# A change to a kernel

A Trainium2 kernel in Tile. Each change is traced through the code before it is run; then its result is given, and at the end why.

## The reference

~~~python
import math
import jax, jax.numpy as jnp
from jax import lax
import numpy as np
D_MODEL = 1024
BATCH = 1
SEQ = 256
DEPTH = 2
N_META = 16
N_MIXERS = 2
POOL_WINDOWS = (2, 4, 8, 16)
N_POOL_GROUPS = len(POOL_WINDOWS)
POOL_GROUP = D_MODEL // N_POOL_GROUPS
DIFF_HEAD_DIM = 64
DIFF_HEADS = D_MODEL // (2 * DIFF_HEAD_DIM)
D_FF = 256 * ((8 * D_MODEL // 3 + 255) // 256)
Q_BLOCK = 128
EPS = 1e-6
N_POOL_LAYERS = (DEPTH + 1) // 2
N_ATTN_LAYERS = DEPTH // 2
kernel_name = 'hybrid_pool_diffattn_macaron'
def rmsnorm(x, g):
    xf = x.astype(jnp.float32)
    y = xf * lax.rsqrt(jnp.mean(xf * xf, axis=-1, keepdims=True) + EPS)
    return (y * g.astype(jnp.float32)).astype(x.dtype)
def swiglu(h, w1, w3, w2):
    return (jax.nn.silu(h @ w1) * (h @ w3)) @ w2
def lambda_init_fn(layer_idx):
    return 0.8 - 0.6 * math.exp(-0.3 * layer_idx)
def causal_multiscale_pool(h, w, b, scale):
    bsz, L, D = h.shape
    hf = h.astype(jnp.float32)
    cs = jnp.pad(jnp.cumsum(hf, axis=1), ((0, 0), (1, 0), (0, 0)))
    hg = hf.reshape(bsz, L, N_POOL_GROUPS, POOL_GROUP)
    csg = cs.reshape(bsz, L + 1, N_POOL_GROUPS, POOL_GROUP)
    t = jnp.arange(L)
    pooled = []
    for g, win in enumerate(POOL_WINDOWS):
        lo = jnp.maximum(t + 1 - win, 0)
        cnt = (t + 1 - lo).astype(jnp.float32)
        pooled.append((csg[:, 1:, g] - csg[:, lo, g]) / cnt[None, :, None])
    pooled = jnp.stack(pooled, axis=2)
    diff = (pooled - hg).astype(h.dtype)
    y = jnp.einsum('blgc,gcd->blgd', diff, w) + b
    return y.reshape(bsz, L, D) * scale
def diff_attention(h, w_qkv, w_o, lq1, lk1, lq2, lk2, subln_g, lambda_init):
    bsz, L, D = h.shape
    H, d = DIFF_HEADS, DIFF_HEAD_DIM
    q, k, v = jnp.split(h @ w_qkv, 3, axis=-1)
    q = q.reshape(bsz, L, H, 2, d)
    k = k.reshape(bsz, L, H, 2, d)
    v = v.reshape(bsz, L, H, 2 * d)
    lam = (jnp.exp(jnp.sum(lq1.astype(jnp.float32) * lk1.astype(jnp.float32)))
           - jnp.exp(jnp.sum(lq2.astype(jnp.float32) * lk2.astype(jnp.float32)))
           + lambda_init)
    n_blk = -(-L // Q_BLOCK)
    Lp = n_blk * Q_BLOCK
    qb = jnp.pad(q, ((0, 0), (0, Lp - L), (0, 0), (0, 0), (0, 0)))
    qb = qb.reshape(bsz, n_blk, Q_BLOCK, H, 2, d).transpose(1, 0, 2, 3, 4, 5)
    key_pos = jnp.arange(L)
    neg = jnp.finfo(jnp.float32).min
    def block(args):
        qi, i = args
        s = jnp.einsum('bqhcd,bkhcd->bhcqk', qi, k).astype(jnp.float32) * (d ** -0.5)
        qpos = i * Q_BLOCK + jnp.arange(Q_BLOCK)
        mask = key_pos[None, :] <= qpos[:, None]
        p = jax.nn.softmax(jnp.where(mask, s, neg), axis=-1)
        a = p[:, :, 0] - lam * p[:, :, 1]
        return jnp.einsum('bhqk,bkhe->bqhe', a.astype(v.dtype), v)
    o = lax.map(block, (qb, jnp.arange(n_blk)))
    o = o.transpose(1, 0, 2, 3, 4).reshape(bsz, Lp, H, 2 * d)[:, :L]
    o = rmsnorm(o, subln_g) * (1.0 - lambda_init)
    return o.reshape(bsz, L, H * 2 * d) @ w_o
def setup_inputs(seed: int = 0) -> dict:
    key = jax.random.key(seed)
    ks = jax.random.split(key, 20)
    f32 = jnp.float32
    nrm = lambda k, s, sc: jax.random.normal(k, s, f32) * sc
    gain = lambda k, s: 1.0 + 0.02 * jax.random.normal(k, s, f32)
    NP, NA = N_POOL_LAYERS, N_ATTN_LAYERS
    return {
        'x': jax.random.normal(ks[0], (BATCH, SEQ, D_MODEL), f32),
        'meta_tokens': nrm(ks[1], (N_META, D_MODEL), 1.0),
        'ffn_norm_pre': gain(ks[2], (DEPTH, 2, D_MODEL)),
        'ffn_norm_post': gain(ks[3], (DEPTH, 2, D_MODEL)),
        'ffn_w1': nrm(ks[4], (DEPTH, 2, D_MODEL, D_FF), D_MODEL ** -0.5),
        'ffn_w3': nrm(ks[5], (DEPTH, 2, D_MODEL, D_FF), D_MODEL ** -0.5),
        'ffn_w2': nrm(ks[6], (DEPTH, 2, D_FF, D_MODEL), D_FF ** -0.5),
        'mix_norm_pre': gain(ks[7], (DEPTH, D_MODEL)),
        'mix_norm_post': gain(ks[8], (DEPTH, D_MODEL)),
        'pool_w': nrm(ks[9], (NP, N_POOL_GROUPS, POOL_GROUP, POOL_GROUP), POOL_GROUP ** -0.5),
        'pool_b': nrm(ks[10], (NP, N_POOL_GROUPS, POOL_GROUP), 0.01),
        'pool_scale': 1.0 + 0.1 * jax.random.normal(ks[11], (NP, D_MODEL), f32),
        'attn_w_qkv': nrm(ks[12], (NA, D_MODEL, 3 * D_MODEL), D_MODEL ** -0.5),
        'attn_w_o': nrm(ks[13], (NA, D_MODEL, D_MODEL), D_MODEL ** -0.5),
        'attn_lambda_q1': nrm(ks[14], (NA, DIFF_HEAD_DIM), 0.1),
        'attn_lambda_k1': nrm(ks[15], (NA, DIFF_HEAD_DIM), 0.1),
        'attn_lambda_q2': nrm(ks[16], (NA, DIFF_HEAD_DIM), 0.1),
        'attn_lambda_k2': nrm(ks[17], (NA, DIFF_HEAD_DIM), 0.1),
        'attn_subln': gain(ks[18], (NA, 2 * DIFF_HEAD_DIM)),
    }
def reference(x, meta_tokens, ffn_norm_pre, ffn_norm_post, ffn_w1, ffn_w3, ffn_w2,
              mix_norm_pre, mix_norm_post, pool_w, pool_b, pool_scale,
              attn_w_qkv, attn_w_o, attn_lambda_q1, attn_lambda_k1, attn_lambda_q2,
              attn_lambda_k2, attn_subln):
    bsz = x.shape[0]
    meta = jnp.broadcast_to(meta_tokens[None].astype(x.dtype), (bsz, N_META, x.shape[-1]))
    h = jnp.concatenate([meta, x], axis=1)
    for i in range(DEPTH):
        f = swiglu(rmsnorm(h, ffn_norm_pre[i, 0]), ffn_w1[i, 0], ffn_w3[i, 0], ffn_w2[i, 0])
        h = h + 0.5 * rmsnorm(f, ffn_norm_post[i, 0])
        hn = rmsnorm(h, mix_norm_pre[i])
        j = i // N_MIXERS
        if i % N_MIXERS == 0:
            m = causal_multiscale_pool(hn, pool_w[j], pool_b[j], pool_scale[j])
        else:
            m = diff_attention(hn, attn_w_qkv[j], attn_w_o[j], attn_lambda_q1[j],
                               attn_lambda_k1[j], attn_lambda_q2[j], attn_lambda_k2[j],
                               attn_subln[j], lambda_init_fn(i))
        h = h + rmsnorm(m, mix_norm_post[i])
        f = swiglu(rmsnorm(h, ffn_norm_pre[i, 1]), ffn_w1[i, 1], ffn_w3[i, 1], ffn_w2[i, 1])
        h = h + 0.5 * rmsnorm(f, ffn_norm_post[i, 1])
    return h[:, N_META:]
_drawn_inputs = setup_inputs
def setup_inputs(seed=0):
    import zlib
    import numpy as np
    out = dict(_drawn_inputs(seed))
    spreads = {}
    factors = {'ffn_norm_post': 3.119,
     'attn_lambda_q1': 200.0,
     'attn_subln': 200.0,
     'mix_norm_pre': 3.01,
     'mix_norm_post': 3.499}
    for name, (base, spread) in spreads.items():
        noise = np.random.default_rng([zlib.crc32(name.encode()), seed]).standard_normal(out[name].shape)
        drawn = base * np.exp(spread * noise) if base else spread * noise
        out[name] = __import__('jax').numpy.asarray(drawn.astype(out[name].dtype))
    for name, factor in factors.items():
        out[name] = (out[name] * factor).astype(out[name].dtype)
    return out
~~~

## The kernel

This version passes the check below. Parts that the changes do not touch are left out, as marked.

~~~python
import math
from contextlib import ExitStack
import concourse.bass as bass
import concourse.tile as tile
from concourse import mybir
from concourse._compat import with_exitstack
from concourse.masks import make_identity
F32 = mybir.dt.float32
F32R = mybir.dt.float32r
AF = mybir.ActivationFunctionType
ALU = mybir.AluOpType
ENG = mybir.EngineType
PSUM = bass.MemoryType.PSUM
P = 128
D = 1024
NK = D // P
NMETA = 16
SEQ = 256
L = NMETA + SEQ
FF = 2816
NB = FF // P
H = 8
HD = 64
EPS = 1e-6
WINDOWS = (2, 4, 8, 16)
NEG = -3.0e38
LAMBDA_INIT = 0.8 - 0.6 * math.exp(-0.3)
UNIT = 1024
W2_CUT = (8, 7, 7)
RAW_BUFS = 6
WT_BUFS = 8
SLACK = 1
EARLY = 3
AHEAD = 1
WARM = 3
ROT = 0
REFILL_POOL = (6, 7)
REFILL = [[0, 0, 0, 0, 1, 1, 2, 2]] * 5
C_FPRE, C_FPOST, C_MPRE, C_MPOST, C_PB, C_PS, C_SUB = 0, 32, 64, 80, 96, 104, 112
C_ALL = 113
class Weights:
    def __init__(self, nc, raw_pool, pool, units):
        self.nc, self.raw_pool, self.pool, self.units = nc, raw_pool, pool, units
        self.raws, self.parts = {}, {}
        self.loaded = self.highs = self.done = self.used = 0
    def _load(self):
        u = self.loaded
        src, n = self.units[u][:2]
        self.raws[u] = self.raw_pool.tile([P, UNIT], F32, tag="raw", name="raw")
        self.nc.sync.dma_start(out=self.raws[u][:, :n], in_=src)
        self.loaded += 1
    def load_ahead(self, upto=10 ** 9):
        while self.loaded < min(len(self.units), self.done + RAW_BUFS, upto):
            self._load()
    def _high(self):
        u = self.highs
        if u == len(self.units):
            return
        self.load_ahead()
        n = self.units[u][1]
        self.highs += 1
        if len(self.units[u]) > 2:
            self.nc.scalar.copy(out=self.units[u][2], in_=self.raws[u][:, :n])
            return
        hi = self.pool.tile([P, UNIT], F32R, tag="whi", name="whi", bufs=WT_BUFS + 1)
        self.nc.scalar.copy(out=hi[:, :n], in_=self.raws[u][:, :n])
        self.parts[u] = [hi, None]
    def split(self, count=1):
        for _ in range(count):
# ... lines 70 to 78 left out
            lo = self.pool.tile([P, UNIT], F32R, tag="wlo", name="wlo")
# ... lines 80 to 83 left out
    def take(self):
        while len(self.units[self.used]) > 2:
            self.used += 1
        u = self.used
        while self.done <= u:
            self.split()
        self.used += 1
        return self.parts.pop(u)
    def refill(self, limit=1, held=0):
        self.split(max(0, min(limit, self.used - held + WT_BUFS - SLACK - self.done)))
@with_exitstack
def trunk(ctx, tc, ht, w13a, w13b, w2t, w2n, wqkva, wqkv, wo, wp, vec, lamv, mask, band, fix, gpost, out):
    nc = tc.nc
    ctx.enter_context(tc.manual_schedule(engines={ENG.PE, ENG.Activation, ENG.DVE, ENG.SP}))
    const = ctx.enter_context(tc.tile_pool(name="const", bufs=1))
    act = ctx.enter_context(tc.tile_pool(name="act", bufs=1))
    raw_pool = ctx.enter_context(tc.tile_pool(name="raw", bufs=RAW_BUFS))
    wt = ctx.enter_context(tc.tile_pool(name="wt", bufs=WT_BUFS))
    tmp = ctx.enter_context(tc.tile_pool(name="tmp", bufs=2))
    units = []
    early = ExitStack()
    bands = early.enter_context(tc.tile_pool(name="bands", bufs=1, side="right")).tile([P, 4, 672], F32R, name="bands")
    def up_units(i, b):
        return [(w13b[i, b - 3, c], 1024) for c in range(2)]
    def ffn_units(i):
        units.extend((w13a[i, k], 768) for k in range(NK))
        for b in range(3, NB):
            units.extend(up_units(i, b))
            if i == 0 and b % 4 == 0 and b < 20:
                units.append((band[:, b // 4 - 1], 672, bands[:, b // 4 - 1]))
        for j in range(NK):
            at = 0
            for m in W2_CUT:
                units.append((w2t[i, j, :, at * P:(at + m) * P], m * P))
                at += m
# ... lines 119 to 131 left out
    h = [act.tile([P, L], F32, name=f"h{j}", tag=f"h{j}") for j in range(NK)]
    vt = const.tile([P, C_ALL], F32, name="vt")
# ... lines 134 to 137 left out
    ones = const.tile([P, P], F32, name="ones")
    nc.gpsimd.memset(ones, -0.5 / D)
    ones_e = const.tile([P, P], F32, name="ones_e")
    nc.gpsimd.memset(ones_e, -0.5 / P)
    eps_c = const.tile([P, 1], F32, name="eps_c")
    nc.gpsimd.memset(eps_c, EPS)
    zero_c = const.tile([P, 1], F32, name="zero_c")
    nc.gpsimd.memset(zero_c, 0.0)
    ident = const.tile([P, P], F32, name="ident")
    make_identity(nc, ident)
    dummy = const.tile([P, 1], F32, name="dummy")
    nc.scalar.activation(out=dummy, in_=eps_c, func=AF.Abs_reciprocal_sqrt)
    half = const.tile([P, 32], F32, name="half")
    pbs = const.tile([P, NK], F32, name="pbs")
    psg = const.tile([P, NK], F32, name="psg")
    subg = const.tile([P, 1], F32, name="subg")
    pbg = const.tile([P, NK], F32, name="pbg")
    fix_t = const.tile([P, 4, NMETA], F32, name="fix_t")
    nc.gpsimd.dma_start(out=fix_t, in_=fix)
    def mm3(out_ap, a, b, start, stop):
        nc.tensor.matmul(out_ap, lhsT=a[0], rhs=b[0], start=start, stop=False)
        nc.tensor.matmul(out_ap, lhsT=a[1], rhs=b[0], start=False, stop=False)
        nc.tensor.matmul(out_ap, lhsT=a[0], rhs=b[1], start=False, stop=stop)
    def wcol(parts, c, n=P):
        return parts[0][:, c:c + n], parts[1][:, c:c + n]
    def xcol(x, lo, hi):
        return x[0][:, lo:hi], x[1][:, lo:hi]
    def warm(bank, operand, count, n=256):
        idle = bank()
        for _ in range(count):
            nc.tensor.matmul(idle[:, :n], lhsT=operand[:, 0:P], rhs=operand[:, 0:n], start=True, stop=True)
    def newton(out, y, s, n, off):
        t = tmp.tile([P, L], F32, tag="nt", name="nt", bufs=1)[:, :n]
        nc.vector.tensor_tensor(t, y, y, ALU.mult)
        nc.vector.scalar_tensor_tensor(t, s, off, t, ALU.add, ALU.mult)
        nc.vector.scalar_tensor_tensor(out, t, 1.5, y, ALU.add, ALU.mult)
    def rsqrt_table(s, n, eps, tag, width=L):
        y = tmp.tile([P, width], F32, tag=f"ny{tag}", name="ny", bufs=1)[:, :n]
        nc.scalar.activation(out=y, in_=s, func=AF.Abs_reciprocal_sqrt, scale=-2.0, bias=eps_c if eps else zero_c)
        return y
    def rsqrt(s, n, eps, tag, width=L, ahead=None):
        y = rsqrt_table(s, n, eps, tag, width)
        if ahead is not None:
            table(ahead, y[:, 0:1])
        newton(y, y, s, n, -0.5 * EPS if eps else 0.0)
        return y
    def table(func, src):
        nc.scalar.activation(out=dummy, in_=src, func=func)
    class Residual:
        def __init__(self, post, gcol):
            self.post, self.g = post, gcol
            self.n = post.n if post else L
            self.sq = [None] * NK
            self.x = [None] * NK
            self.hi = [None] * NK
        def begin(self):
            n = self.n
            for j, (a, b) in enumerate(self.post.ab):
                t = tmp.tile([P, L], F32, tag="rt", name="rt")
                nc.vector.tensor_tensor(t[:, :n], b[:, :n], self.post.y, ALU.mult)
                self.hi[j] = act.tile([P, L], F32R, tag=f"xhi{j}", name="xhi")
                nc.vector.tensor_tensor(self.hi[j][:, :n], a[:, :n], t[:, :n], ALU.add)
            self.post.refine()
            self.product(0)
        def product(self, j):
            n = self.n
            t = tmp.tile([P, L], F32, tag="rt", name="rt")
            nc.vector.tensor_tensor(t[:, :n], self.post.bt[j][:, :n], self.post.r[:, :n], ALU.mult)
            self.t = t
        def tile(self, j):
            n, g = self.n, vt[:, self.g + j:self.g + j + 1]
            hj = h[j][:, :n]
            nc.vector.tensor_tensor(hj, hj, self.t[:, :n], ALU.add)
            hi = self.hi[j]
            if hi is None:
                hi = act.tile([P, L], F32R, tag=f"xhi{j}", name="xhi")
                nc.scalar.mul(out=hi[:, :n], in_=hj, mul=g)
            sq = tmp.tile([P, L], F32, tag="rsq", name="rsq", bufs=3)
            nc.scalar.activation(out=sq[:, :n], in_=hj, func=AF.Square)
            self.sq[j] = sq
            if j < NK - 1:
                self.product(j + 1)
            if j:
                self.square(j - 1)
            lo = act.tile([P, L], F32R, tag=f"xlo{j}", name="xlo")
            nc.vector.scalar_tensor_tensor(lo[:, :n], hj, g, hi[:, :n].bitcast(F32), ALU.mult, ALU.subtract)
            if j == NK - 1:
                self.square(j)
            self.x[j] = (hi, lo)
        def square(self, j):
            n = self.n
            if j == 0:
                return
            acc = tmp.tile([P, L], F32, tag="acc", name="acc")
            prev = self.sq[0] if j == 1 else self.acc
            nc.vector.tensor_tensor(acc[:, :n], prev[:, :n], self.sq[j][:, :n], ALU.add)
            self.acc = acc
    class Start(Residual):
        def begin(self):
            pass
        def tile(self, j):
            hi = act.tile([P, L], F32R, tag=f"xhi{j}", name="xhi")
            lo = act.tile([P, L], F32R, tag=f"xlo{j}", name="xlo")
            g = vt[:, self.g + j:self.g + j + 1]
            nc.scalar.mul(out=hi, in_=h[j], mul=g)
            nc.vector.scalar_tensor_tensor(lo, h[j], g, hi.bitcast(F32), ALU.mult, ALU.subtract)
            sq = tmp.tile([P, L], F32, tag="rsq", name="rsq", bufs=3)
            nc.scalar.activation(out=sq, in_=h[j], func=AF.Square)
            self.sq[j] = sq
            self.x[j] = (hi, lo)
            self.square(j)
    class Post:
        def __init__(self, n, gains, next_gain, ahead=AHEAD):
            self.n, self.gains, self.next, self.ahead, self.acc = n, gains, next_gain, ahead, None
            self.ab = []
            self.bt = [None] * NK
            self.sq = [None] * NK
        def first(self, j):
            if j >= self.ahead:
                return
            n, g = self.n, vt[:, self.next + j:self.next + j + 1]
            a = act.tile([P, L], F32, tag=f"xlo{j}", name="a")
            b = act.tile([P, L], F32, tag=f"xhi{j}", name="b")
            nc.scalar.mul(out=a[:, :n], in_=h[j][:, :n], mul=g)
            nc.scalar.mul(out=b[:, :n], in_=self.bt[j][:, :n], mul=g)
            self.ab.append((a, b))
        def scaled(self, j, y, bias=None):
            self.bt[j] = act.tile([P, L], F32, tag=f"bt{j}", name="bt")
            o, g = self.bt[j][:, :self.n], self.gains[:, j:j + 1]
            if bias is None:
                nc.scalar.mul(out=o, in_=y, mul=g)
            else:
                nc.scalar.activation(out=o, in_=y, func=AF.Identity, scale=g, bias=bias)
        def squared(self, j, y, scale=1.0, bias=0.0, add=True):
            n = self.n
            sq = tmp.tile([P, L], F32, tag="sq", name="sq", bufs=3)
            nc.scalar.activation(out=sq[:, :n], in_=y, func=AF.Square, scale=scale, bias=bias)
            self.sq[j] = sq
            if add and j < NK - 1:
                self.add(j)
        def add(self, j):
            n, sq = self.n, self.sq[j]
            if self.acc is None:
                self.acc = sq
            else:
                acc = tmp.tile([P, L], F32, tag="pacc", name="pacc")
                nc.vector.tensor_tensor(acc[:, :n], self.acc[:, :n], sq[:, :n], ALU.add)
                self.acc = acc
        def rms(self, bank, eps):
            n = self.n
            s = bank()
            nc.tensor.matmul(s[:, :n], lhsT=ones, rhs=self.acc[:, :n], start=True, stop=False)
            nc.tensor.matmul(s[:, :n], lhsT=ones, rhs=self.sq[NK - 1][:, :n], start=False, stop=True)
            self.s, self.off = s[:, :n], -0.5 * EPS if eps else 0.0
            self.y = rsqrt_table(self.s, n, eps, "r1")
        def refine(self):
            self.r = tmp.tile([P, L], F32, tag="r1", name="r1", bufs=1)
            newton(self.r[:, :self.n], self.y, self.s, self.n, self.off)
    def first_blocks(res, us, spans, sums, refill):
        parts = {}
        def go(k, pairs, start=False, stop=False):
            for a, x in pairs:
                for q, n in enumerate(spans):
                    nc.tensor.matmul(us[q][:, :n], lhsT=parts[k][a][:, q * P:(q + 1) * P], rhs=x[:, :n],
                                     start=start, stop=stop)
                start = False
        res.begin()
        ahead = sum(x is not None for x in res.hi)
        for k in range(ahead):
            parts[k] = w.take()
            go(k, [(0, res.hi[k]), (1, res.hi[k])], start=k == 0)
        for k in range(NK):
            res.tile(k)
            hi, lo = res.x[k]
            if k >= ahead:
                parts[k] = w.take()
                go(k, [(0, hi)], start=k == 0)
                if k == NK - 1:
                    sums()
                go(k, [(1, hi)])
            go(k, [(0, lo)], stop=k == NK - 1)
            w.refill(refill[k])
    class Gate:
        def __init__(self, n, r2, pool, per_block):
            self.n, self.r2, self.pool, self.per_block = n, r2, pool, per_block
            self.parts = {}
        def scale(self, u1):
            a = tmp.tile([P, L], F32, tag="ua", name="ua", bufs=3)
            nc.vector.tensor_tensor(a[:, :self.n], u1[:, :self.n], self.r2[:, :self.n], ALU.mult)
            return a
        def silu(self, a):
            self.s = a
            nc.scalar.activation(out=a[:, :self.n], in_=a[:, :self.n], func=AF.Silu)
            return a
        def product(self, b, s, u3):
            n, name = self.n, f"{b}" if self.per_block else ""
            bufs = 1 if self.per_block else 5
            nc.vector.tensor_tensor(s[:, :n], u3[:, :n], s[:, :n], ALU.mult)
            hi = self.pool.tile([P, n], F32R, tag="ghi" + name, name="ghi", bufs=bufs)
            lo = self.pool.tile([P, n], F32R, tag="glo" + name, name="glo", bufs=bufs)
            nc.scalar.copy(out=hi, in_=s[:, :n])
            self.parts[b] = (hi, lo)
            self.left = (lo, s, hi)
        def low(self):
            lo, s, hi = self.left
            nc.vector.tensor_tensor(lo, s[:, :self.n], hi.bitcast(F32), ALU.subtract)
        def group(self, us):
            ss = [self.silu(self.scale(us[2 * b])) for b in range(3)]
            left = []
            for b in range(3):
                self.product(b, ss[b], us[2 * b + 1])
                left.append(self.left)
            w.refill(1)
            for self.left in left:
                self.low()
            w.refill(1)
    def ffn(i, res, ps, post):
        n = L
        def bank():
            return ps.tile([P, 512], F32, tag="bank", name="bank")
        with tc.tile_pool(name=f"ffn{i}", bufs=1, reuse_waits="tile") as gp:
            us = [bank() for _ in range(6)]
            s2 = bank()
            first_blocks(res, us, [n] * 6,
                         lambda: nc.tensor.matmul(s2[:, :n], lhsT=ones, rhs=res.acc, start=True, stop=True), REFILL[i])
            r2 = rsqrt(s2[:, :n], n, True, "r2", ahead=AF.Silu)
            post.acc = tmp.tile([P, L], F32, tag="pacc", name="pacc")
            nc.vector.tensor_scalar(post.acc, s2[:, :n], -0.5 * EPS, -2.0 * EPS * D / P, ALU.add, ALU.mult)
            gate = Gate(n, r2, gp, True)
            gate.group(us)
            for b in range(3, NB):
                u1, u3 = bank(), bank()
                for c, u in enumerate((u1, u3)):
                    parts = w.take()
                    for k in range(NK):
                        mm3(u[:, :n], wcol(parts, k * P), res.x[k], k == 0, k == NK - 1)
                    if c == 0:
                        s = gate.silu(gate.scale(u1))
                        w.refill(2)
                    else:
                        gate.product(b, s, u3)
                        w.refill(1)
                        gate.low()
            table(AF.Abs_reciprocal_sqrt, gate.s[:, 0:1])
            for j in range(NK):
                y = bank()
                b = 0
                for q, m in enumerate(W2_CUT):
                    parts = w.take()
                    for o in range(m):
                        mm3(y[:, :n], wcol(parts, o * P), gate.parts[b], b == 0, b == NB - 1)
                        b += 1
                    if j < NK - 1 or q == 0:
                        w.refill(2)
                post.squared(j, y[:, :n])
                if j < NK - 1:
                    post.scaled(j, y[:, :n])
                    post.first(j)
            post.rms(bank, False)
            post.scaled(NK - 1, y[:, :n])
    def pool_mix(res, ps, post):
        def bank():
            return ps.tile([P, 512], F32, tag="bank", name="bank")
        tok = ((0, P), (P, 2 * P), (2 * P, L))
        rows = (P, P, NMETA)
        z = [[bank() for _ in rows] for _ in range(2)]
        sums = bank()[:, 0:3]
        idle = bank()
        nc.vector.memset(sums, 0.0)
        res.begin()
        def inner(g, kc):
            for ti, m in enumerate(rows):
                x = xcol(res.x[2 * g + kc], *tok[ti])
                mm3(z[g // 2][ti][:m, (g % 2) * 256:(g % 2 + 1) * 256], x,
                    wcol(parts, ((g % 2) * 2 + kc) * 256, 256), kc == 0, kc == 1)
        for j in range(NK):
            res.tile(j)
            if j % 4 == 0:
                parts = w.take()
            inner(j // 2, 0) if j % 2 == 0 else None
            if j == NK - 1:
                for ti, m in enumerate(rows):
                    nc.tensor.matmul(sums[:m, ti:ti + 1], lhsT=res.acc[:, tok[ti][0]:tok[ti][1]], rhs=ones[:, 0:1],
                                     start=True, stop=True)
            inner(j // 2, 1) if j % 2 else None
            warm(lambda: idle, parts[0], WARM)
        r2 = rsqrt(sums, 3, True, "rc", 3)
        warm(lambda: idle, parts[0], 24)
        with tc.tile_pool(name="poolw", bufs=1, reuse_waits="tile") as pw:
            zs = []
            for q in range(2):
                row = []
                for ti, m in enumerate(rows):
                    zhi = pw.tile([P, 512], F32R, tag=f"zhi{q}{ti}", name="zhi")
                    zlo = pw.tile([P, 512], F32R, tag=f"zlo{q}{ti}", name="zlo")
# ... lines 433 to 463 left out
    def attention(res, ap, mask_t, nlam, lam, bank_of):
        lam_t, lp, ls = lam
        def bank():
            return bank_of[0]()
        o_parts = [None] * H
        st = {}
        def evac_q(hh, q):
            qf = ap.tile([P, SEQ], F32, tag="qf", name="qf", bufs=3)
            nc.vector.tensor_tensor(qf, q[:, :SEQ], st["r2"][:, :SEQ], ALU.mult)
            st[hh] = {"q": qf}
        def evac_k(hh, k):
            kf = ap.tile([P, L], F32, tag="kf", name="kf", bufs=3)
            nc.vector.tensor_tensor(kf[:, NMETA:], k[:, :SEQ], st["r2"][:, :SEQ], ALU.mult)
            nc.vector.tensor_tensor(kf[:, :NMETA], k[:, SEQ:L], st["r2"][:, SEQ:L], ALU.mult)
            st[hh]["k"] = kf
        def evac_v(hh, v):
            vf = ap.tile([P, L], F32, tag="vf", name="vf", bufs=3)
            nc.scalar.copy(out=vf, in_=v[:, :L])
            st[hh]["v"] = vf
        def scores(hh):
            qf, kf = st[hh]["q"], st[hh]["k"]
            out_s = []
            for c in range(2):
                rows = slice(c * HD, (c + 1) * HD)
                b = bank()
                nc.tensor.matmul(b[:, 0:144], lhsT=qf[rows, :P], rhs=kf[rows, :144], start=True, stop=True)
                nc.tensor.matmul(b[:, 144:144 + L], lhsT=qf[rows, P:], rhs=kf[rows, :], start=True, stop=True)
                out_s.append(b)
            return out_s
        def vtrans(hh):
            vf = st[hh]["v"]
            b = bank()
            nc.tensor.transpose(b[:, 0:P], vf[:, 0:P], ident)
            nc.tensor.transpose(b[:, P:2 * P], vf[:, P:2 * P], ident)
            nc.tensor.transpose(b[:16, 2 * P:3 * P], vf[:, 2 * P:L], ident)
            vh = ap.tile([P, 3 * P], F32, tag="vh", name="vh", bufs=3)
            rc = st["rc"]
            for c, m in ((0, P), (1, P), (2, 16)):
                nc.scalar.mul(out=vh[:m, c * P:(c + 1) * P], in_=b[:m, c * P:(c + 1) * P], mul=rc[:m, c:c + 1])
            st[hh]["vh"] = vh
        def softmax_max(hh, sb):
            mx = ap.tile([P, 4], F32, tag="mx", name="mx")
            es = []
            for c in range(2):
                for i, (s, m, n) in enumerate(((sb[c][:, 0:144], mask_t[:, 128:L], 144), (sb[c][:, 144:144 + L], mask_t, L))):
                    t = ap.tile([P, n], F32, tag=f"sc{c}{i}", name="sc")
                    nc.vector.tensor_tensor_reduce(out=t, in0=s, in1=m, scale=1.0, scalar=NEG, op0=ALU.add, op1=ALU.max,
                                                   accum_out=mx[:, 2 * c + i:2 * c + i + 1])
                    es.append(t)
            nc.vector.tensor_scalar(mx, mx, -(HD ** -0.5), None, ALU.mult)
            st[hh]["es"] = (es, mx)
        def softmax_exp(hh):
            es, mx = st[hh]["es"]
            sm = ap.tile([P, 4], F32, tag="sm", name="sm")
            for q in range(4):
                nc.scalar.activation(out=es[q], in_=es[q], func=AF.Exp, scale=HD ** -0.5, bias=mx[:, q:q + 1],
                                     accum_out=sm[:, q:q + 1])
            st[hh]["sm"] = sm
        def softmax_mix(hh):
            es, sm = st[hh]["es"][0], st[hh]["sm"]
            nc.vector.reciprocal(sm, sm)
            at = []
            for i in range(2):
                nc.vector.tensor_scalar(es[2 + i], es[2 + i], sm[:, 2 + i:3 + i], nlam, ALU.mult, ALU.mult)
            for i, n in ((0, 144), (1, L)):
                a = ap.tile([P, n], F32, tag=f"a{i}", name="a", bufs=3)
                nc.vector.scalar_tensor_tensor(a, es[i], sm[:, i:i + 1], es[2 + i], ALU.mult, ALU.add)
                at.append(a)
            st[hh]["a"] = at
        def atrans(hh):
            a0, a1 = st[hh]["a"]
            b1, b2 = bank(), bank()
            nc.tensor.transpose(b1[:, 0:P], a0[:, 16:144], ident)
            nc.tensor.transpose(b1[:, P:2 * P], a1[:, 16:144], ident)
            nc.tensor.transpose(b1[:, 2 * P:3 * P], a1[:, 144:272], ident)
            nc.tensor.transpose(b2[:16, 0:P], a0[:, 0:16], ident)
            nc.tensor.transpose(b2[:16, P:2 * P], a1[:, 0:16], ident)
            at = ap.tile([P, 3 * P], F32, tag="at", name="at")
            am = ap.tile([16, 2 * P], F32, tag="am", name="am")
            nc.scalar.copy(out=at, in_=b1[:, 0:3 * P])
            nc.scalar.copy(out=am, in_=b2[:16, 0:2 * P])
            st[hh]["at"] = (at, am)
        def mix(hh):
            vh = st[hh]["vh"]
            at, am = st[hh]["at"]
            o = bank()
            nc.tensor.matmul(o[:, 0:256], lhsT=vh[:, 0:P], rhs=at[:, 0:256], start=True, stop=False)
            nc.tensor.matmul(o[:, P:256], lhsT=vh[:, P:2 * P], rhs=at[:, 256:384], start=False, stop=False)
            nc.tensor.matmul(o[:, 0:256], lhsT=vh[:16, 2 * P:3 * P], rhs=am, start=False, stop=True)
            sq = ap.tile([P, SEQ], F32, tag="osq", name="osq")
            nc.scalar.activation(out=sq, in_=o[:, :SEQ], func=AF.Square)
            st[hh]["o"] = (o, sq)
        def norm(hh):
            n = SEQ
            o, sq = st[hh]["o"]
            s = bank()
            nc.tensor.matmul(s[:, :n], lhsT=ones_e, rhs=sq, start=True, stop=True)
            y = ap.tile([P, SEQ], F32, tag="oy", name="oy")
            nc.scalar.activation(out=y, in_=s[:, :n], func=AF.Ln, scale=-2.0, bias=eps_c)
            nc.scalar.activation(out=y, in_=y, func=AF.Exp, scale=-0.5)
            st[hh]["n"] = (s, y)
        def scale_o(hh):
            n = SEQ
            o = st[hh]["o"][0]
            s, y = st[hh]["n"]
            newton(y, y, s[:, :n], n, -0.5 * EPS)
            of = ap.tile([P, SEQ], F32, tag="of", name="of")
            nc.vector.scalar_tensor_tensor(of, o[:, :SEQ], subg, y, ALU.mult, ALU.mult)
            hi = ap.tile([P, SEQ], F32R, tag=f"ohi{hh}", name="ohi", bufs=1)
            lo = ap.tile([P, SEQ], F32R, tag=f"olo{hh}", name="olo", bufs=1)
            nc.scalar.copy(out=hi, in_=of)
            nc.vector.tensor_tensor(lo, of, hi.bitcast(F32), ALU.subtract)
            o_parts[hh] = (hi, lo)
        us = [bank() for _ in range(6)]
        spans = [SEQ, L, L] * 2
        s2 = bank()
        nc.vector.memset(s2[:, 300:303], 0.0)
        def sums():
            nc.tensor.matmul(s2[:, :L], lhsT=ones, rhs=res.acc, start=True, stop=True)
            for ti, m in enumerate((P, P, NMETA)):
                nc.tensor.matmul(s2[:m, 300 + ti:301 + ti], lhsT=res.acc[:, ti * P:ti * P + m], rhs=ones[:, 0:1],
                                 start=True, stop=True)
        first_blocks(res, us, spans, sums, REFILL[3])
        st["r2"] = rsqrt(s2[:, :L], L, True, "r2")
        st["rc"] = rsqrt(s2[:, 300:303], 3, True, "rc", 3)
        nc.scalar.preload_act_table_set("natural_log_exp_and_others")
        nc.vector.tensor_tensor(lp, lam_t[:, 0::2, :], lam_t[:, 1::2, :], ALU.mult)
        nc.vector.tensor_reduce(ls, lp, mybir.AxisListType.X, ALU.add)
        nc.scalar.activation(out=ls, in_=ls, func=AF.Exp)
        nc.vector.tensor_tensor(nlam, ls[:, 1:2], ls[:, 0:1], ALU.subtract)
        nc.vector.tensor_scalar(nlam, nlam, -LAMBDA_INIT, None, ALU.add)
        for hh in range(2):
            evac_q(hh, us[3 * hh])
            evac_k(hh, us[3 * hh + 1])
            evac_v(hh, us[3 * hh + 2])
        def project(c):
            n = SEQ if c == 0 else L
            b = bank()
            parts = w.take()
            for k in range(NK):
                mm3(b[:, :n], wcol(parts, k * P), xcol(res.x[k], 0, n), k == 0, k == NK - 1)
            return b
        evac_q(2, project(0))
        w.refill(1)
        evac_k(2, project(1))
        sb = scores(0)
# ... lines 610 to 616 left out
        softmax_exp(1)
        w.refill(1)
        softmax_mix(0)
        sb = scores(2)
        vtrans(2)
        softmax_max(2, sb)
        w.refill(2)
        softmax_exp(2)
        softmax_mix(1)
        mixed = {3: (0,), 4: (1,), 5: (2, 3), 6: (4,), 7: (5,)}
        ready = ()
        for hh in range(3, H):
# ... lines 629 to 631 left out
            evac_q(hh, q)
            w.refill(1)
            softmax_mix(hh - 1)
            evac_k(hh, project(1))
            if hh == H - 1:
                for _ in range(ROT):
                    bank()
            ready = mixed[hh]
            for m in ready:
                atrans(m)
            w.refill(2)
            evac_v(hh, project(2))
            for m in ready:
# ... lines 645 to 655 left out
    def attn_out(o_parts, steps, pu, py, post, bank_of):
        atrans, mix, norm, scale_o = steps
        bank_of[0] = lambda: pu.tile([P, 512], F32, tag="u", name="u")
        n = SEQ
        ys, parts = [], []
        for j in range(4):
            ys.append(py.tile([P, 512], F32, tag="y", name="y"))
            parts.append(w.take())
        def heads(j, lo, hi):
            for hh in range(lo, hi):
                mm3(ys[j][:, :n], wcol(parts[j], hh * P), o_parts[hh], hh == 0, hh == H - 1)
        atrans(6)
# ... lines 668 to 678 left out
        for lo in (5, 6):
            for j in range(4):
                heads(j, lo, lo + 1)
        w.refill(2, held=4)
        for j in range(NK):
            if j >= 4:
                ys.append(py.tile([P, 512], F32, tag="y", name="y"))
# ... lines 686 to 689 left out
            if j < NK - 1:
                post.scaled(j, ys[j][:, :n])
                post.first(j)
                w.refill(1, held=max(0, 3 - j))
            if j == 5:
                table(AF.Abs_reciprocal_sqrt, post.bt[5][:, 0:1])
        post.rms(bank_of[0], True)
        post.scaled(NK - 1, ys[NK - 1][:, :n])
    def last_ffn(res, fp, pu, py):
        n = SEQ
        def ubank():
            return pu.tile([P, 512], F32, tag="u", name="u")
        def ybank():
            return py.tile([P, 512], F32, tag="y", name="y")
        gp = fp.tile([P, D], F32, name="gp")
        nc.sync.dma_start(out=gp, in_=gpost)
        us = [ubank() for _ in range(4)] + [ybank() for _ in range(2)]
        s2 = ybank()
        def sums():
            nc.tensor.matmul(s2[:, :n], lhsT=ones, rhs=res.acc[:, :n], start=True, stop=True)
            for t in range(2):
                nc.tensor.matmul(s2[:, 300 + t:301 + t], lhsT=res.acc[:, t * P:(t + 1) * P], rhs=ones[:, 0:1],
                                 start=True, stop=True)
        first_blocks(res, us, [n] * 6, sums, REFILL[4])
        r2 = rsqrt(s2[:, :n], n, True, "r2", ahead=AF.Silu)
        epsb = fp.tile([P, 2], F32, name="epsb")
        nc.vector.tensor_scalar(epsb, s2[:, 300:302], -0.5 * EPS, -2.0 * EPS, ALU.add, ALU.mult)
        gate = Gate(n, r2, fp, False)
        gate.group(us)
        gs = gate.parts
        hn = [fp.tile([P, D], F32, name=f"hn{t}", tag=f"hn{t}") for t in range(2)]
        def down(b):
            parts = w.take()
            g = gs.pop(b)
            for t in range(2):
                for d in range(2):
                    mm3(ys[t][d], xcol(g, t * P, (t + 1) * P), wcol(parts, d * 512, 512), b == 0, b == NB - 1)
        for b in range(3, NB):
            u1, u3 = ybank() if b == 3 else ubank(), ubank()
            for c, u in enumerate((u1, u3)):
                parts = w.take()
                for k in range(NK):
                    mm3(u[:, :n], wcol(parts, k * P), xcol(res.x[k], 0, n), k == 0, k == NK - 1)
                if c == 0:
                    s = gate.silu(gate.scale(u1))
                    w.refill(2)
                else:
                    gate.product(b, s, u3)
                    w.refill(1)
                    gate.low()
            if b == 3:
# ... lines 741 to 750 left out
        last = [(w.take(), gs.pop(b)) for b in range(NB - 3, NB)]
        for t in range(2):
            ms = fp.tile([P, 2], F32, tag="ms", name="ms", bufs=2)
            yg = fp.tile([P, D], F32, tag="yg", name="yg", bufs=2)
            junk = fp.tile([P, 512], F32, tag="junk", name="junk", bufs=2)
            o = fp.tile([P, D], F32, tag="o", name="o", bufs=2)
            for d in range(2):
                y = ys[t][d]
                for q, (parts, g) in enumerate(last):
                    mm3(y, xcol(g, t * P, (t + 1) * P), wcol(parts, d * 512, 512), False, q == 2)
                nc.scalar.activation(out=junk, in_=y, func=AF.Square, scale=1.0 / 32.0, accum_out=ms[:, d:d + 1])
                if d == 0:
                    part = fp.tile([P, 1], F32, tag="part", name="part", bufs=2)
                    nc.vector.tensor_tensor(part, ms[:, 0:1], epsb[:, t:t + 1], ALU.add)
                else:
                    v = fp.tile([P, 1], F32, tag="v", name="v", bufs=2)
                    r = fp.tile([P, 1], F32, tag="r", name="r", bufs=2)
                    q = fp.tile([P, 1], F32, tag="q", name="q", bufs=2)
                    nc.scalar.activation(out=r, in_=ms[:, 1:2], func=AF.Abs_reciprocal_sqrt, bias=part)
                    nc.vector.tensor_scalar(v, ms[:, 1:2], part, -0.5, ALU.add, ALU.mult)
                c = slice(d * 512, (d + 1) * 512)
                nc.vector.scalar_tensor_tensor(yg[:, c], y, 0.5, gp[:, c], ALU.mult, ALU.mult)
            nc.vector.scalar_tensor_tensor(q, r, r, v, ALU.mult, ALU.mult)
            nc.vector.scalar_tensor_tensor(r, q, 1.5, r, ALU.add, ALU.mult)
            for q, (c0, c1) in enumerate(((0, 512), (512, 768), (768, 1024))):
                nc.vector.scalar_tensor_tensor(o[:, c0:c1], yg[:, c0:c1], r, hn[t][:, c0:c1], ALU.mult, ALU.add)
                (nc.scalar if t and q == 1 else nc.sync).dma_start(out=out[t, :, c0:c1], in_=o[:, c0:c1])
    nc.vector.tensor_scalar(half, vt[:, C_FPOST:C_FPOST + 32], 0.5, None, ALU.mult)
    mp0, mp1 = C_MPOST, C_MPOST + NK
    with tc.tile_pool(name="ps", bufs=8, space=PSUM) as ps:
        warm(lambda: ps.tile([P, 512], F32, tag="bank", name="bank"), ones, 11, P)
        post = Post(L, half[:, 0:8], C_MPRE, 0)
        ffn(0, Start(None, C_FPRE), ps, post)
        nc.vector.tensor_tensor(pbs, vt[:, C_PB:C_PB + NK], vt[:, C_PS:C_PS + NK], ALU.mult)
        nc.vector.tensor_tensor(psg, vt[:, C_PS:C_PS + NK], vt[:, mp0:mp1], ALU.mult)
        nc.vector.tensor_tensor(pbg, pbs, vt[:, mp0:mp1], ALU.mult)
        nc.vector.tensor_scalar(subg, vt[:, C_SUB:C_SUB + 1], 1.0 - LAMBDA_INIT, None, ALU.mult)
        res = Residual(post, C_MPRE)
        post = Post(L, psg, C_FPRE + 8)
        pool_mix(res, ps, post)
        early.close()
        res = Residual(post, C_FPRE + 8)
        post = Post(L, half[:, 8:16], C_FPRE + 16)
        ffn(1, res, ps, post)
        res = Residual(post, C_FPRE + 16)
        post = Post(L, half[:, 16:24], C_MPRE + 8)
        ffn(2, res, ps, post)
        res = Residual(post, C_MPRE + 8)
        post = Post(SEQ, vt[:, mp1:mp1 + NK], C_FPRE + 24)
        late = ExitStack()
        ap = late.enter_context(tc.tile_pool(name="attn", bufs=2, reuse_waits="tile"))
        mask_t = ap.tile([P, L], F32, name="mask_t", bufs=1)
        nc.sync.dma_start(out=mask_t, in_=mask)
        lam_t = ap.tile([P, 4, HD], F32, name="lam_t", bufs=1)
        nc.sync.dma_start(out=lam_t, in_=lamv)
        lp = ap.tile([P, 2, HD], F32, name="lp", bufs=1)
        ls = ap.tile([P, 2], F32, name="ls", bufs=1)
        nlam = ap.tile([P, 1], F32, name="nlam", bufs=1)
        bank_of = [lambda: ps.tile([P, 512], F32, tag="bank", name="bank")]
        o_parts, steps = attention(res, ap, mask_t, nlam, (lam_t, lp, ls), bank_of)
    with tc.tile_pool(name="pu", bufs=4, space=PSUM, reuse_waits="tile") as pu, \
            tc.tile_pool(name="py", bufs=4, space=PSUM, reuse_waits="tile") as py:
        attn_out(o_parts, steps, pu, py, post, bank_of)
        late.close()
        with tc.tile_pool(name="ffn3", bufs=1, reuse_waits="tile") as fp:
            last_ffn(Residual(post, C_FPRE + 24), fp, pu, py)
def _layout(x, meta_tokens, ffn_norm_pre, ffn_norm_post, ffn_w1, ffn_w3, ffn_w2, mix_norm_pre, mix_norm_post,
            pool_w, pool_b, pool_scale, attn_w_qkv, attn_w_o, attn_lambda_q1, attn_lambda_k1, attn_lambda_q2,
# ... lines 819 to 821 left out
    def cols(a):
        return np.asarray(a).reshape(-1, P).T
# ... lines 824 to 857 left out
def kernel(**inputs):
# ... lines 859 to 865 left out
    for name, a in laid.items():
        arrays[f"in_{name}"] = a
        args.append(nc.dram_tensor(f"in_{name}", a.shape, mybir.dt.from_np(a.dtype), kind="ExternalInput").ap())
    args.append(nc.dram_tensor("out_0", (2, P, D), F32, kind="ExternalOutput").ap())
# ... lines 870 to 875 left out
~~~

## The check

Each version is built for the chip and then run in the instruction-level simulator with its race detector on. The run must end, and the outputs must be finite and agree with the reference within bounds. A version can fail by a data race, a semaphore race, a deadlock, NaN or inf, wrong values, a read of memory that it has not written, or a refusal by the build. The simulator fills memory that was never written with NaN and refuses most reads of bytes that still belong to an earlier tile. Tile gives a tile its slot at its first write; tiles of one tag take their slots in the order in which the code first writes them, while other ready work may be reordered; a deadlock over slots is found when the kernel is built.

## Change 1, to the kernel above

~~~diff
--- before.py
+++ after.py
@@ -31,9 +31,9 @@
 WT_BUFS = 8
 SLACK = 1
 EARLY = 3
-AHEAD = 1
+AHEAD = (0, 1, 1, 1, 1)
+ORDER = [(0, 1, 2, 3, 4, 5, 6, 7)] * 5
 WARM = 3
-ROT = 0
 REFILL_POOL = (6, 7)
 REFILL = [[0, 0, 0, 0, 1, 1, 2, 2]] * 5
 C_FPRE, C_FPOST, C_MPRE, C_MPOST, C_PB, C_PS, C_SUB = 0, 32, 64, 80, 96, 104, 112
@@ -186,8 +186,9 @@
     class Residual:
         def __init__(self, post, gcol):
             self.post, self.g = post, gcol
+            self.t = self.sq = None
             self.n = post.n if post else L
-            self.sq = [None] * NK
+            self.acc = None
             self.x = [None] * NK
             self.hi = [None] * NK
         def begin(self):
@@ -198,13 +199,14 @@
                 self.hi[j] = act.tile([P, L], F32R, tag=f"xhi{j}", name="xhi")
                 nc.vector.tensor_tensor(self.hi[j][:, :n], a[:, :n], t[:, :n], ALU.add)
             self.post.refine()
-            self.product(0)
         def product(self, j):
             n = self.n
             t = tmp.tile([P, L], F32, tag="rt", name="rt")
             nc.vector.tensor_tensor(t[:, :n], self.post.bt[j][:, :n], self.post.r[:, :n], ALU.mult)
             self.t = t
-        def tile(self, j):
+        def tile(self, j, after=None):
+            if self.t is None:
+                self.product(j)
             n, g = self.n, vt[:, self.g + j:self.g + j + 1]
             hj = h[j][:, :n]
             nc.vector.tensor_tensor(hj, hj, self.t[:, :n], ALU.add)
@@ -214,28 +216,28 @@
                 nc.scalar.mul(out=hi[:, :n], in_=hj, mul=g)
             sq = tmp.tile([P, L], F32, tag="rsq", name="rsq", bufs=3)
             nc.scalar.activation(out=sq[:, :n], in_=hj, func=AF.Square)
-            self.sq[j] = sq
-            if j < NK - 1:
-                self.product(j + 1)
-            if j:
-                self.square(j - 1)
+            self.t = None
+            if after is not None:
+                self.product(after)
+                self.flush()
+            self.sq = sq
             lo = act.tile([P, L], F32R, tag=f"xlo{j}", name="xlo")
             nc.vector.scalar_tensor_tensor(lo[:, :n], hj, g, hi[:, :n].bitcast(F32), ALU.mult, ALU.subtract)
-            if j == NK - 1:
-                self.square(j)
+            if after is None:
+                self.flush()
             self.x[j] = (hi, lo)
-        def square(self, j):
-            n = self.n
-            if j == 0:
+        def flush(self):
+            n, sq, self.sq = self.n, self.sq, None
+            if self.acc is None or sq is None:
+                self.acc = sq
                 return
             acc = tmp.tile([P, L], F32, tag="acc", name="acc")
-            prev = self.sq[0] if j == 1 else self.acc
-            nc.vector.tensor_tensor(acc[:, :n], prev[:, :n], self.sq[j][:, :n], ALU.add)
+            nc.vector.tensor_tensor(acc[:, :n], self.acc[:, :n], sq[:, :n], ALU.add)
             self.acc = acc
     class Start(Residual):
         def begin(self):
             pass
-        def tile(self, j):
+        def tile(self, j, after=None):
             hi = act.tile([P, L], F32R, tag=f"xhi{j}", name="xhi")
             lo = act.tile([P, L], F32R, tag=f"xlo{j}", name="xlo")
             g = vt[:, self.g + j:self.g + j + 1]
@@ -243,11 +245,11 @@
             nc.vector.scalar_tensor_tensor(lo, h[j], g, hi.bitcast(F32), ALU.mult, ALU.subtract)
             sq = tmp.tile([P, L], F32, tag="rsq", name="rsq", bufs=3)
             nc.scalar.activation(out=sq, in_=h[j], func=AF.Square)
-            self.sq[j] = sq
+            self.sq = sq
             self.x[j] = (hi, lo)
-            self.square(j)
+            self.flush()
     class Post:
-        def __init__(self, n, gains, next_gain, ahead=AHEAD):
+        def __init__(self, n, gains, next_gain, ahead):
             self.n, self.gains, self.next, self.ahead, self.acc = n, gains, next_gain, ahead, None
             self.ab = []
             self.bt = [None] * NK
@@ -293,7 +295,7 @@
         def refine(self):
             self.r = tmp.tile([P, L], F32, tag="r1", name="r1", bufs=1)
             newton(self.r[:, :self.n], self.y, self.s, self.n, self.off)
-    def first_blocks(res, us, spans, sums, refill):
+    def first_blocks(res, us, spans, sums, refill, order):
         parts = {}
         def go(k, pairs, start=False, stop=False):
             for a, x in pairs:
@@ -306,17 +308,21 @@
         for k in range(ahead):
             parts[k] = w.take()
             go(k, [(0, res.hi[k]), (1, res.hi[k])], start=k == 0)
-        for k in range(NK):
-            res.tile(k)
+        for i, k in enumerate(order):
+            last = i == NK - 1
+            res.tile(k, None if last else order[i + 1])
             hi, lo = res.x[k]
             if k >= ahead:
                 parts[k] = w.take()
                 go(k, [(0, hi)], start=k == 0)
-                if k == NK - 1:
+                if last:
                     sums()
                 go(k, [(1, hi)])
-            go(k, [(0, lo)], stop=k == NK - 1)
-            w.refill(refill[k])
+            elif last:
+                sums()
+            go(k, [(0, lo)], stop=last)
+            left = [t for t in range(ahead) if t not in order[:i + 1]]
+            w.refill(refill[i], held=len(parts) - left[0] if left else 0)
     class Gate:
         def __init__(self, n, r2, pool, per_block):
             self.n, self.r2, self.pool, self.per_block = n, r2, pool, per_block
@@ -359,7 +365,7 @@
             us = [bank() for _ in range(6)]
             s2 = bank()
             first_blocks(res, us, [n] * 6,
-                         lambda: nc.tensor.matmul(s2[:, :n], lhsT=ones, rhs=res.acc, start=True, stop=True), REFILL[i])
+                         lambda: nc.tensor.matmul(s2[:, :n], lhsT=ones, rhs=res.acc, start=True, stop=True), REFILL[i], ORDER[i])
             r2 = rsqrt(s2[:, :n], n, True, "r2", ahead=AF.Silu)
             post.acc = tmp.tile([P, L], F32, tag="pacc", name="pacc")
             nc.vector.tensor_scalar(post.acc, s2[:, :n], -0.5 * EPS, -2.0 * EPS * D / P, ALU.add, ALU.mult)
@@ -411,7 +417,7 @@
                 mm3(z[g // 2][ti][:m, (g % 2) * 256:(g % 2 + 1) * 256], x,
                     wcol(parts, ((g % 2) * 2 + kc) * 256, 256), kc == 0, kc == 1)
         for j in range(NK):
-            res.tile(j)
+            res.tile(j, j + 1 if j < NK - 1 else None)
             if j % 4 == 0:
                 parts = w.take()
             inner(j // 2, 0) if j % 2 == 0 else None
@@ -583,7 +589,7 @@
             for ti, m in enumerate((P, P, NMETA)):
                 nc.tensor.matmul(s2[:m, 300 + ti:301 + ti], lhsT=res.acc[:, ti * P:ti * P + m], rhs=ones[:, 0:1],
                                  start=True, stop=True)
-        first_blocks(res, us, spans, sums, REFILL[3])
+        first_blocks(res, us, spans, sums, REFILL[3], ORDER[3])
         st["r2"] = rsqrt(s2[:, :L], L, True, "r2")
         st["rc"] = rsqrt(s2[:, 300:303], 3, True, "rc", 3)
         nc.scalar.preload_act_table_set("natural_log_exp_and_others")
@@ -633,9 +639,6 @@
             w.refill(1)
             softmax_mix(hh - 1)
             evac_k(hh, project(1))
-            if hh == H - 1:
-                for _ in range(ROT):
-                    bank()
             ready = mixed[hh]
             for m in ready:
                 atrans(m)
@@ -710,7 +713,7 @@
             for t in range(2):
                 nc.tensor.matmul(s2[:, 300 + t:301 + t], lhsT=res.acc[:, t * P:(t + 1) * P], rhs=ones[:, 0:1],
                                  start=True, stop=True)
-        first_blocks(res, us, [n] * 6, sums, REFILL[4])
+        first_blocks(res, us, [n] * 6, sums, REFILL[4], ORDER[4])
         r2 = rsqrt(s2[:, :n], n, True, "r2", ahead=AF.Silu)
         epsb = fp.tile([P, 2], F32, name="epsb")
         nc.vector.tensor_scalar(epsb, s2[:, 300:302], -0.5 * EPS, -2.0 * EPS, ALU.add, ALU.mult)
@@ -779,24 +782,24 @@
     mp0, mp1 = C_MPOST, C_MPOST + NK
     with tc.tile_pool(name="ps", bufs=8, space=PSUM) as ps:
         warm(lambda: ps.tile([P, 512], F32, tag="bank", name="bank"), ones, 11, P)
-        post = Post(L, half[:, 0:8], C_MPRE, 0)
+        post = Post(L, half[:, 0:8], C_MPRE, AHEAD[0])
         ffn(0, Start(None, C_FPRE), ps, post)
         nc.vector.tensor_tensor(pbs, vt[:, C_PB:C_PB + NK], vt[:, C_PS:C_PS + NK], ALU.mult)
         nc.vector.tensor_tensor(psg, vt[:, C_PS:C_PS + NK], vt[:, mp0:mp1], ALU.mult)
         nc.vector.tensor_tensor(pbg, pbs, vt[:, mp0:mp1], ALU.mult)
         nc.vector.tensor_scalar(subg, vt[:, C_SUB:C_SUB + 1], 1.0 - LAMBDA_INIT, None, ALU.mult)
         res = Residual(post, C_MPRE)
-        post = Post(L, psg, C_FPRE + 8)
+        post = Post(L, psg, C_FPRE + 8, AHEAD[1])
         pool_mix(res, ps, post)
         early.close()
         res = Residual(post, C_FPRE + 8)
-        post = Post(L, half[:, 8:16], C_FPRE + 16)
+        post = Post(L, half[:, 8:16], C_FPRE + 16, AHEAD[2])
         ffn(1, res, ps, post)
         res = Residual(post, C_FPRE + 16)
-        post = Post(L, half[:, 16:24], C_MPRE + 8)
+        post = Post(L, half[:, 16:24], C_MPRE + 8, AHEAD[3])
         ffn(2, res, ps, post)
         res = Residual(post, C_MPRE + 8)
-        post = Post(SEQ, vt[:, mp1:mp1 + NK], C_FPRE + 24)
+        post = Post(SEQ, vt[:, mp1:mp1 + NK], C_FPRE + 24, AHEAD[4])
         late = ExitStack()
         ap = late.enter_context(tc.tile_pool(name="attn", bufs=2, reuse_waits="tile"))
         mask_t = ap.tile([P, L], F32, name="mask_t", bufs=1)
~~~

### Trace

**1. Hunks in diff order.**
- Constants: `AHEAD` becomes a tuple, `ORDER` is five identity orders, `ROT` goes.
- `Residual.__init__`: `self.sq` changes from a list of eight to one slot; `self.acc` and `self.t` start as None.
- `begin`: loses `self.product(0)` (tag "rt", 2 buffers).
- `Residual.tile`: gains `after`; the product of the next tile and the accumulation are now guarded by it. Tags "rt", "rsq" (3), "acc" (2), `xhi{j}`, `xlo{j}`.
- `square(j)` becomes `flush()`, which consumes `self.sq`.
- `Start.tile`: sets `self.sq`, then calls `flush()` at once.
- `Post`: `ahead` has no default.
- `first_blocks`: walks `order`, adds `elif last: sums()`, and gives `refill` a `held` value.
- `ffn`, `attention`, `last_ffn`: pass `ORDER[...]`. `pool_mix`: passes `j + 1` or None.
- The `ROT` loop is removed. The five `Post` calls pass `AHEAD[0..4]`.

**2. Constants and Post.** The old values were 0 for the first `Post` and the default 1 for the other four. `AHEAD = (0, 1, 1, 1, 1)` gives 0, 1, 1, 1, 1, and all five calls pass the argument. `if j >= self.ahead` therefore compares integers as before. The `ROT` loop ran `range(0)`, so dropping it removes no bank allocation. Nothing changes here.

**3. The moved `product(0)`: does anything read `self.t` before it is written?** `tile` opens with `if self.t is None: self.product(j)`, and `__init__` sets None, so tile 0 writes its product first. It reads `self.post.r`, written by `refine()` in `begin`, and `bt[0]`, written by `scaled`. For later tiles, tile 0 sets `self.t = None` after the add into `hj` and then calls `product(1)`; tile 1 finds a tile and skips its own call. `Start.tile` uses neither. The addressing is right for every j.

**4. Could the move make a slot cycle?** Between `begin` and tile 0 stand `w.take()` and the matmuls on `res.hi[0]`. Those need `hi[0]` and weight parts, not the "rt" product. The first "rt" tile in `begin` is last read by the add into `hi[0]`, earlier in the code. In tile j, the product of the next tile takes the other "rt" slot, whose last reader was the previous `hj` add, also earlier on DVE. No wait points forward.

**5. `first_blocks` with identity order.** With `ahead` = 1: at i = 0, `order[:1]` holds 0, so `left` is empty and `held` is 0; the same holds at i = 3 and i = 7. With `ahead` = 0 the list is always empty. `last` is true only at i = 7, k = 7, where `k >= ahead`, so `sums()` runs in the first branch, between the high and low weight passes, as before. The `elif` is never entered. `start` falls on k = 0 and `stop` on k = 7. Matmul order and flags are unchanged.

**6. `Start`: are all eight squares summed?** Tile 0: `self.sq = sq0`, `flush` finds `acc` None and sets it to sq0. Tile 1: `acc = sq0 + sq1`. Tile 4 adds sq4, and tile 7 adds sq7. Each flush follows its own assignment, so all eight are in. `ffn(0)` is sound.

**7. `Residual.tile`: does the delayed flush sum all eight?** The lines are:

`if after is not None:` / `self.product(after)` / `self.flush()`, then `self.sq = sq`, and later `if after is None: self.flush()`.

- Tile 0, after = 1: `self.sq` is None and `acc` is None; flush leaves `acc` None. Then `self.sq = sq0`.
- Tile 1, after = 2: flush takes sq0, so `acc = sq0`. Then `self.sq = sq1`.
- Tile 2: `acc = sq0 + sq1`; pending sq2.
- Tile 4: flush adds sq3; pending sq4.
- Tile 6, after = 7: flush adds sq5; pending sq6.
- Tile 7, after = None: the guarded block is skipped, so no flush occurs before `self.sq = sq`. That assignment replaces the pending sq6 with sq7. The final flush adds sq7.

So `acc` = sq0 + … + sq5 + sq7. The old code called `self.square(j - 1)` under `if j:`, outside the `j < NK - 1` test, so at j = 7 it added sq6 and then sq7. The new version drops sq6.

**8. Does something else recover sq6?** `sums()` reads only `res.acc`, as does the token-sum matmul in `pool_mix`. No printed line holds another reference to sq6. Its tile is written by ScalarE and has no reader; the "rsq" slot can still be released after that write, so no unwritten read or stall arises.

**9. Size of the error.** Every `Residual` is hit: pool, ffn 1, ffn 2, attention and the last ffn. The mean square lacks 128 of 1024 channels, roughly one eighth, so the inverse root is about 7% too large, varying by token. In `pool_mix` the following norm cancels much of a per-token factor. In the ffn blocks, `Silu` of a scaled `u1` is not a scaled `Silu`, so the direction of the output changes, and the post norm cannot cancel that. In attention both q and k carry `st["r2"]`, so scores grow by about 14%, under a pre-norm gain near 3; the softmax weights move clearly. All values stay finite: the sum remains positive. `newton` uses the same short sum and converges to its root.

**10. Other hazards.** sq0 is aliased as `acc` until tile 2's flush, and sq3 is the first tile to need its slot; the read comes first in code order. `acc` alternates over two buffers, each read by the next add. `pool_mix`, `_layout`, `attn_out` and `kernel` are partly left out; the finding does not depend on those lines.

**11. Weighing.** No ordering, space or operand fault appeared. The certain fault is the overwritten sq6 in tile 7 of every `Residual`, present on every schedule. The build and simulation are expected to finish, with finite outputs that miss the reference beyond the bounds of a kernel that otherwise keeps split-precision products.

Verdict before the run: it gives wrong values (chance of passing: 3 in 100).

### Result

The version gave wrong values.

~~~text
output 0 (1, 256, 1024): relative error 7.093e-02 (under 2e-2 is asked for); farthest at (0, 172, 594): -4.678767204284668 for -1.5463736057281494
~~~

## Trying a fix

Step 7 found this fault: in tile 7 of `Residual.tile`, `self.sq = sq` replaces the unflushed sq6. The relative error 7.093e-02 against 2e-2 on output 0 fits its short sum. A repair must flush the pending square before that assignment in every tile.

~~~diff
--- before.py
+++ after.py
@@ -220,5 +220,5 @@
             if after is not None:
                 self.product(after)
-                self.flush()
+            self.flush()
             self.sq = sq
             lo = act.tile([P, L], F32R, tag=f"xlo{j}", name="xlo")
~~~

With the flush outside the guard, tile 7 adds sq6 before sq7 takes the slot, and the last flush adds sq7, so all eight squares are summed. In tile 0 the flush still meets two None values. The seventh addition takes the other "acc" buffer, whose reader came earlier, as in the version that passed. A second fault hidden by the wrong values remains possible in the left-out lines, but seems unlikely. Chance of passing: 96 in 100.

The patched version passed the check.

The pass confirms that flushing before the overwrite is enough to meet the bounds. It cures the fault and gives up no part of the change; the patched version was not run on a chip. The non-identity orders that `ORDER` allows were not exercised: `ORDER[0]` with another first entry needs `start=i == 0` for `start=k == 0`, and weight units that `w.take()` hands out in that order. "A repair must flush" is too strict: a second pending slot, emptied with the first at the end of tile 7, would also serve.

## Why change 1 failed

The deciding rule, that a one-place slot is emptied before it is refilled, comes from the code. Before the change two things protected these lines: `self.sq` was a list with a place for each tile, and `if j:` before `self.square(j - 1)` stood outside the `j < NK - 1` test. A chip would compute the same short sum from the failing version's instructions; it was not run there.

The trace in hindsight. The forecast was right, and by the real cause. Step 7 decided it, and its walk recounts correctly. One slip, in step 10: `acc` "alternates over two buffers, each read by the next add". In the failing version `Residual.tile` makes six `acc` tiles for each `Residual`, five by tiles 2 to 6 and one by the final flush, and the last is read by the sums matmul. It did not touch the verdict. Step 9's 7% and 14% recount as sqrt(8/7) and 8/7, at about equal power per tile. Its remark that the norm in `pool_mix` cancels much of the factor rested on lines left out. The pass of the patched version settles the ordering doubts of steps 4 and 10 for the simulator only; a deadlock over slots would have been found when the kernel was built.

To carry over. When a per-index list is replaced by one pending slot that is flushed a step late, run the last trip by hand and check that the slot is emptied on every branch before it is assigned again.
